# A change to a kernel

A Trainium2 kernel in raw Bass. Each change is traced through the code before it is run; then its result is given, and at the end why.

## The inputs

From the reference program:

~~~python
D_MODEL = 1024
BATCH = 1
SEQ = 512
DEPTH = 1
N_MIXERS = 2
HEAD_DIM = 64
MIX_WIDTH = 3 * D_MODEL // 4
MEM_WIDTH = D_MODEL - MIX_WIDTH
MEM_HEADS = 4
MEM_HEAD_DIM = MEM_WIDTH // MEM_HEADS
MEM_TOKENS = 256
RWKV_HEADS = MIX_WIDTH // HEAD_DIM
DECAY_LORA = 64
ICLR_LORA = 64
GATE_LORA = 128
RWKV_COLS = 3 * MIX_WIDTH + DECAY_LORA + ICLR_LORA + GATE_LORA
RWKV_IN = RWKV_COLS + MEM_WIDTH
DIFF_HEADS = MIX_WIDTH // (2 * HEAD_DIM)
DIFF_IN = 3 * MIX_WIDTH + MEM_WIDTH
D_FF = 4 * D_MODEL
N_RWKV_LAYERS = (DEPTH + N_MIXERS - 1) // N_MIXERS
N_DIFF_LAYERS = DEPTH // N_MIXERS
Q_BLOCK = 128
RMS_EPS = 1e-6
GN_EPS = 64e-5
GRID_W = 64
NA_HEADS = 8
NA_KH_MAX = 8
NA_KW = 16
NA_QCB = NA_KW
NA_SPAN = 2 * NA_KW
SW_HEADS = 8
SW_KV_HEADS = 2
SW_WINDOW = 128
SW_BLOCK = 128
T5_BUCKETS = 32
T5_MAX_DIST = 128
FFN_HIDDEN = -(-8 * D_MODEL // (3 * 256)) * 256
A_W = NA_HEADS * HEAD_DIM
B_QW = SW_HEADS * HEAD_DIM
B_KVW = SW_KV_HEADS * HEAD_DIM
IN_WIDTH = sum(IN_WIDTHS)
def setup_inputs(seed=0):
    out = dict(first_inputs(seed))
    for name, value in second_inputs(seed + 1).items():
        if name != "x":
            out[name + "_2"] = value
    return out
def setup_inputs(seed=0):
    import zlib
    import numpy as np
    out = dict(_drawn_inputs(seed))
    spreads = {}
    factors = {'mem_norm_g': 8.0,
     'mem_q_norm_g': 8.0,
     'mem_k_norm_g': 8.0,
     'rw_w2': 5.353,
     'rw_a0': 3.283,
     'rw_k_k': 2.709,
     'rw_lnx_b': 8.0,
     'norm_mix_2': 5.753,
     'q_norm_a_2': 8.0,
     'k_norm_a_2': 8.0,
     'rpb_a_2': 8.0,
     'q_norm_b_2': 8.0,
     'k_norm_b_2': 8.0,
     'sink_b_2': 8.0,
     't5_table_2': 8.0,
     'norm_ffn_2': 8.0}
    for name, (base, spread) in spreads.items():
        noise = np.random.default_rng([zlib.crc32(name.encode()), seed]).standard_normal(out[name].shape)
        drawn = base * np.exp(spread * noise) if base else spread * noise
        out[name] = jnp.asarray(drawn.astype(out[name].dtype))
    for name, factor in factors.items():
        out[name] = (out[name] * factor).astype(out[name].dtype)
    return out
~~~

## The kernel

This version passes the check below. Parts that the changes do not touch are left out, as marked.

~~~python
import itertools
import numpy as np
import concourse.bass as bass
from concourse import mybir
F = mybir.dt.float32
R = mybir.dt.float32r
ALU = mybir.AluOpType
ACT = mybir.ActivationFunctionType
AXX = mybir.AxisListType.X
# ... lines 10 to 16 stand in the diff
GN_EPS = 64e-5
CONSTS = [("bd64", 128), ("mean", 128), ("ident", 128),
          ("mneg", 128), ("mpos", 128), ("inclneg", 128), ("inclnegs", 64), ("inclpos", 128),
          ("level", 128 * 5), ("level1t", 128), ("scan", 512), ("one", 1), ("rmseps", 1), ("gneps", 1), ("zero", 1)]
VECS = [("gmem", 8), ("gmix", 8), ("gffn", 8), ("mu", 20), ("w0", 6), ("a0", 6), ("kk", 6),
        ("ka", 6), ("rk", 6), ("lng", 6), ("lnb", 6), ("gmix2", 8), ("gffn2", 8), ("mq", 1),
        ("mk", 1), ("qa", 1), ("ka2", 1), ("qb", 1), ("kb", 1), ("sink", 8)]
def offsets(table):
# ... lines 25 to 32 left out
class Engine:
    def __init__(self, sem, in_turn=False):
        self.sem, self.ops, self.n, self.seen, self.in_turn = sem, [], 0, {}, in_turn
    def waits(self, need):
        found = {}
        for t in need:
            if t is None:
                continue
            if isinstance(t, list):
# ... lines 42 to 46 left out
    def put(self, fn, need, sem=None, by=1):
# ... lines 48 to 52 left out
        self.ops.append([w, fn, sem, by])
    def tick(self):
        last = self.ops[-1]
# ... lines 56 to 59 left out
    def step(self, fn, *need):
        self.put(fn, need)
        return self.tick()
    def emit(self, eng):
        for w, fn, sem, by in self.ops:
# ... lines 65 to 67 left out
            if sem is not None:
                ins.then_inc(sem, by)
class Ring:
    def __init__(self, items):
        self.items, self.last, self.i = items, [[] for _ in items], 0
    def take(self):
        k = self.i
        while self.last[k] is None:
            k = (k + 1) % len(self.items)
            assert k != self.i
        self.i = (k + 1) % len(self.items)
        last = self.last[k]
        self.last[k] = None
        return k, self.items[k], last
    def free(self, k, *toks):
        self.last[k] = list(toks)
class Act:
    def __init__(self, hi, lo, n):
        self.hi, self.lo, self.tok = hi, lo, [None] * n
def run(gen):
    for _ in gen:
        pass
def block_program(nc, xT, memT, wts, vecs, cst, w2a2, g2, biasA, biasB, out, units):
# ... lines 91 to 97 left out
    top = [base0]
    def sb(name, shape, dt=F):
        n = 4
        for d in shape[1:]:
            n *= d
        n = (n + 31) // 32 * 32
        t = nc.alloc_sbuf_tensor_at(name, list(shape), dt, offset=top[0])
        top[0] += n
        return t
    def sb_at(name, shape, dt, offset):
        return nc.alloc_sbuf_tensor_at(name, list(shape), dt, offset=offset)
    banks = [nc.alloc_psum_tensor(f"bank{i}", [128, 512], F) for i in range(8)]
    D, M, O, Y = Ring(banks[0:2]), Ring(banks[2:6]), Ring(banks[6:7]), Ring(banks[7:8])
# ... lines 111 to 116 stand in the diff
    NW = 3
    Wraw = Ring([sb(f"Wraw{i}", [128, 1024]) for i in range(NW)])
    Wsp = Ring([(sb(f"Whi{i}", [128, 1024], R), sb(f"Wlo{i}", [128, 1024], R)) for i in range(NW)])
    SQ = None
    def c(name, a=0, n=None):
        o, w = C_AT[name]
        return C[:, o + a:o + a + (w if n is None else n)]
    def v(name, j=0):
        o, w = V_AT[name]
        return V[:, o + j:o + j + 1]
    def mm(o, lhsT, rhs, start, stop, *need):
        pe.put(lambda e: e.matmul(o, lhsT, rhs, start=start, stop=stop, skip_group_check=True), need)
    def transpose(o, i, ident, *need):
        pe.put(lambda e: e.transpose(o, i, ident), need)
    def tt(E, o, a, b, op, *need):
        return E.step(lambda e: e.tensor_tensor(o, a, b, op), *need)
    def stt(o, a, s, b, op0, op1, *need):
        return dve.step(lambda e: e.scalar_tensor_tensor(o, a, s, b, op0, op1), *need)
    def ts(E, o, a, s1, s2, op0, op1, *need):
        if s2 is None:
            return E.step(lambda e: e.tensor_scalar(o, a, s1, None, op0), *need)
        return E.step(lambda e: e.tensor_scalar(o, a, s1, s2, op0, op1), *need)
    def actf(o, a, f, scale, bias, *need):
        if bias is None:
            return act.step(lambda e: e.activation(o, a, f, scale=scale), *need)
        return act.step(lambda e: e.activation(o, a, f, scale=scale, bias=bias), *need)
    def copy(E, o, a, *need):
        if E is act:
            return act.step(lambda e: e.copy(o, a), *need)
        return E.step(lambda e: e.tensor_copy(o, a), *need)
    def recip(o, a, *need):
        return dve.step(lambda e: e.reciprocal(o, a), *need)
    def sigmoid(o, a, half_bias, *need):
        return actf(o, a, ACT.Tanh, 0.5, half_bias, *need)
    n_load = [0]
    def load(o, i, *need):
        s = sem(f"ld{n_load[0]}")
        n_load[0] += 1
        sp.put(lambda e: e.dma_start(o, i), need, s, 16)
        return (s, 16)
    st8 = [sb(f"st8{i}", [128, 8])[:] for i in range(2)]
    small = Ring(st8)
    def split(hi, lo, src, *need):
# ... lines 160 to 167 stand in the diff
    t_vd = [ts(dve, omu, mu_all, -1.0, 1.0, ALU.mult, ALU.add, t_v),
            ts(dve, oka, ka_all, -1.0, 1.0, ALU.mult, ALU.add, t_v)]
    hw0, ha0 = VD[:, 29:35], VD[:, 35:41]
    for half_of, name in ((hw0, "w0"), (ha0, "a0")):
        full = V[:, V_AT[name][0]:V_AT[name][0] + 6]
        t_vd.append(ts(dve, half_of, full, 0.5, None, ALU.mult, None, t_v))
    scaled = {}
    for i, name in enumerate(("mq", "qa", "qb")):
        scaled[name] = VD[:, 26 + i:27 + i]
        t_vd.append(ts(dve, scaled[name], v(name), 0.125, None, ALU.mult, None, t_v))
    class Stream:
# ... lines 179 to 181 left out
        def load_ahead(self, n):
            while len(self.loads) < n:
                u = len(self.loads)
                k, raw, last = Wraw.take()
                width = units[u][1]
                s = self.sems[k]
                sp.put(lambda e, raw=raw, u=u, width=width: e.dma_start(raw[:, 0:width], wts[u, :, 0:width]),
                       [last], s, 16)
                self.loads.append((k, raw, (s, 16 * (u // NW + 1))))
        def advance(self, n_split):
            while len(self.splits) < min(n_split, len(units)):
                self.load_ahead(min(len(self.splits) + NW, len(units)))
# ... lines 194 to 196 left out
                kk, (hi, lo), last = Wsp.take()
                toks = split(hi[:, 0:width], lo[:, 0:width], raw[:, 0:width], tok, last)
                Wraw.free(k, toks)
                self.splits.append((kk, hi, lo, toks))
        def get(self, name):
            u = self.got
            assert units[u][0] == name, (units[u][0], name)
            self.got += 1
            self.advance(u + NW - 1)
            return self.splits[u]
        def free(self, unit, tok):
            Wsp.free(unit[0], tok)
    W = Stream()
    def mm3(o, whi, wlo, xhi, xlo, first, last, *need):
# ... lines 211 to 224 stand in the diff
                flush()
            yield
        t = pe.tick()
        if hold is None:
            W.free(unit, t)
# ... lines 230 to 237 stand in the diff
            hi, lo, x = columns(hi), columns(lo), rows(x)
        h = actf(hi, x, ACT.Copy, v(gname, i), None, tok, t_v, *need)
        a.tok[i] = [h, stt(lo, x, v(gname, i), hi.bitcast(F), ALU.mult, ALU.subtract, h, tok, t_v, *need)]
        return a.tok[i]
    def roots(sq, n, mat, scale, bias, floor, *need):
        k, bank, rel = M.take()
        for j in range(n // 128):
            mm(bank[:, 128 * j:128 * j + 128], sq[:, 128 * j:128 * j + 128], c(mat), True, True, rel,
               list(need), t_c)
        t = pe.tick()
        z, st, last = small.take()
        st = st[:, 0:n // 64]
        one = bank[:, 0:n].rearrange("p (j x) -> p j x", x=64)[:, :, 0:1]
        x = actf(st.unsqueeze(2), one, ACT.Sqrt, scale, bias, t, last)
        M.free(k, x)
        if floor is not None:
            x = ts(dve, st, st, floor, None, ALU.max, None, x)
        x = recip(st, st, x)
        wide = sq[:, 0:n].rearrange("p (j x) -> p j x", x=64)
        d = copy(dve, wide, st.unsqueeze(2).broadcast_to([128, n // 64, 64]), x, t)
        small.free(z, d)
        return st, x, d
    def spread(sq, n, need):
        k, bank, rel = M.take()
        for j in range(n // 128):
            transpose(bank[:, 128 * j:128 * j + 128], sq[:, 128 * j:128 * j + 128], c("ident"), rel, need)
# ... lines 264 to 270 left out
        k, bank, t = spread(sq, n, d)
# ... lines 272 to 275 left out
        for _ in range(8):
            next(g1)
        next(norm)
        for _ in range(3):
# ... lines 280 to 287 left out
    def squares_step(i, x, tok, acc, tmp, last, n=T, by_column=False):
# ... lines 289 to 293 left out
        q, tile, free = tmp.take()
        a = actf(turn(tile[:, 0:n]), x, ACT.Square, 1.0, None, tok, free)
        last = tt(pool, acc[:, 0:n], acc[:, 0:n], tile[:, 0:n], ALU.add, a, last)
# ... lines 297 to 302 left out
    def flush():
        now, pend[:] = pend[:], []
        for f in now:
            f()
    def fence():
        return [e.tick() for e in (pe, dve, act, pool) if e.ops]
    def softmax(bank, n, bias, sink, ring, stats, need):
        q, s, last = ring.take()
# ... lines 311 to 317 left out
        m = dve.step(lambda e: e.tensor_reduce(st[:, 0:1], src, AXX, ALU.max), d, slast)
        if sink is None:
            m = ts(dve, st[:, 1:2], st[:, 0:1], -1.0, None, ALU.mult, None, m)
        else:
            m = ts(dve, st[:, 1:2], st[:, 0:1], sink, -1.0, ALU.max, ALU.mult, m)
        x = act.step(lambda e: e.activation(s, src, ACT.Exp, scale=1.0, bias=st[:, 1:2],
                                            accum_out=st[:, 2:3]), m, last)
        yield [d, x] if bias is None else [d]
        r = x
        if sink is not None:
            y = actf(st[:, 4:5], sink, ACT.Exp, 1.0, st[:, 1:2], m)
            r = tt(dve, st[:, 2:3], st[:, 2:3], st[:, 4:5], ALU.add, x, y)
        r = recip(st[:, 3:4], st[:, 2:3], r)
        r = ts(pool, s, s, st[:, 3:4], None, ALU.mult, None, r)
        stats.free(z, r)
        yield q, s, r
    def pipeline(items):
        items, active = list(items), []
        while items or active:
            if items:
                active.append(items.pop(0))
            for g in list(active):
                if next(g, False) is False:
                    active.remove(g)
            yield
    def rounds(n):
        for _ in range(n):
# ... lines 345 to 352 stand in the diff
    def head_norm(src, rs, dst, need, tmp):
        q, raw, last = tmp.take()
        q2, sq, last2 = tmp.take()
        n = src.shape[1]
        a = tt(dve, raw[:, 0:n], src, rs, ALU.mult, need, last)
        b = actf(sq[:, 0:n], raw[:, 0:n], ACT.Square, 1.0, None, a, last2)
        def rest():
            st, x, d = roots(sq, n, "bd64", 1.0, c("rmseps"), None, b)
# ... lines 361 to 366 left out
            pend.append(then)
        pend.append(rest)
        return [a]
    arena = top[0]
    slab = [sb(f"slab{i}", [128, T]) for i in range(3)]
    WA, GD = sb("WA", [128, T]), sb("GD", [128, T])
    w2s, g2s = sb("w2s", [128, 768]), sb("g2s", [128, 768])
    RS = sb("RS", [128, T])
    ftmp = Ring([sb(f"ftmp{i}", [128, T]) for i in range(2)])
    sg, Pi, ta, kf, kn = (sb(n, [128, T]) for n in ("sg", "Pi", "ta", "kf", "kn"))
    Pp = sb("Pp", [128, NC, 65])
    bonus2 = [sb(f"bonus{i}", [128, T]) for i in range(2)]
    PC2 = [sb(f"PC{i}", [128, NC]) for i in range(2)]
    mst = sb("mst", [128, 16])
    mstats = Ring([mst[:, 4 * i:4 * i + 4] for i in range(4)])
    low = top[0]
    memX = sb("memX", [128, 8, 256])
    memH = Act(sb("memHhi", [128, 8, 256], R), sb("memHlo", [128, 8, 256], R), 8)
    x0 = Ring([sb(f"x0{i}", [128, T]) for i in range(4)])
    acc, accm, RSm = sb("acc", [128, T]), sb("accm", [128, 256]), sb("RSm", [128, 256])
    rsn = sb("rsn", [128, 2])
    uhi, ulo = U_AT[0] + 2048, U_AT[1] + 2048
    qm = sb_at("qm", [128, 2, T], F, uhi)
# ... lines 390 to 407 stand in the diff
    t_m = [load(memX[:, 4 * i:4 * i + 4, :], memT[4 * i:4 * i + 4].rearrange("k p n -> p k n"))
           for i in range(2)]
    t_lora, t_rs = {}, []
    def shift(dst, bank, j, t, *need):
        q, z, last = ftmp.take()
        m = tt(dve, z[:], bank[:], RS[:], ALU.mult, t, last, t_rs)
        a = actf(dst[:], z[:], ACT.Copy, omu[:, j:j + 1], None, m, t_vd, *need)
        d = stt(dst[:, 1:T], z[:, 0:T - 1], v("mu", j), dst[:, 1:T], ALU.mult, ALU.add, a)
        ftmp.free(q, d)
        return m, d
    def wa_epi(bank, t):
        m, d = shift(WA, bank, 18, t)
        t_lora["wa"] = [d, actf(WA[0:64, :], WA[0:64, :], ACT.Tanh, 1.0, None, d)]
        return [m]
    def gd_epi(bank, t):
        m, d = shift(GD, bank, 19, t)
        t_lora["gd"] = actf(GD[:], GD[:], ACT.Sigmoid, 1.0, None, d)
        return [m]
    around(tile_t(("rw", 18), H, range(8), wa_epi), tile_t(("rw", 19), H, range(8), gd_epi),
           inverse_rms(acc[:], last, RS, t_rs))
    t_qm, t_km = [None, None], [None, None]
    def qm_epi(i):
        def epi(bank, t):
            def dst(raw, rs, need):
                t_qm[i] = stt(qm[:, i, :], raw, scaled["mq"], rs, ALU.mult, ALU.mult, need, t_vd)
# ... lines 433 to 436 left out
    def km_epi(i):
        def epi(bank, t):
# ... lines 439 to 444 left out
    def mem_norm():
        last = None
        for i in range(8):
            gained(i, memX[:, i, :], t_m[i // 4], "gmem", memH, 256)
            last = squares_step(i, memX[:, i, :], t_m[i // 4], accm, ftmp, last, 256)
            yield
        tm["sq"] = last
    def mem_projections():
        tm["rs"] = []
        norm = inverse_rms(accm[:], tm["sq"], RSm, tm["rs"], n=256, rsn=rsn[:])
        next(norm)
        yield from tile_t(("rw", 20), H, range(8), qm_epi(0))
        run(norm)
        yield from tile_t(("rw", 21), H, range(8), qm_epi(1))
        for i in range(2):
            yield from tile_t(("memk", i), memH, range(8), km_epi(i), n=256)
        got = [D.take(), D.take()]
        for u in range(2):
            unit = W.get(("memv", u))
            for m in range(2):
                k_, bank, rel = got[m]
                for i in range(4):
                    k = 4 * u + i
                    xh, xl = memH.hi[:, k, 128 * m:128 * m + 128], memH.lo[:, k, 128 * m:128 * m + 128]
                    wh, wl = unit[1][:, 256 * i:256 * i + 256], unit[2][:, 256 * i:256 * i + 256]
                    o = bank[:, 0:256]
                    mm(o, xh, wh, k == 0, False, unit[3], rel, memH.tok[k])
                    mm(o, xh, wl, False, False)
                    mm(o, xl, wh, False, k == 7)
                yield
                flush()
            W.free(unit, pe.tick())
        t = pe.tick()
        for m in range(2):
            t_vm.append(actf(vm[:, m, :], got[m][1][:, 0:256], ACT.Copy, rsn[:, m:m + 1], None, t, tm["rs"]))
            D.free(got[m][0], t_vm[-1])
    t_vm = []
    def transposed(p, n, dst, need, pt_ring_tok):
        k, bank, rel = M.take()
# ... lines 484 to 490 left out
    def mem_head(h):
# ... lines 492 to 507 left out
        yield from pipeline([item(j) for j in range(4)])
        k, bank, rel = M.take()
# ... lines 510 to 514 left out
        hi, lo = Uhi[rows_, 6 + kt, :], Ulo[rows_, 6 + kt, :]
        a = copy(act, hi, bank[rows_, :], t)
        yield
        d = tt(dve, lo, bank[rows_, :], hi.bitcast(F), ALU.subtract, a)
        M.free(k, d)
        U.tok[6 + kt] = [U.tok[6 + kt], a, d]
        yield
    def mem_attention():
        for h in range(4):
            yield from mem_head(h)
    t_slab, slab_free = [None] * 3, [[], [], []]
    def slab_epi(i, j):
        def epi(bank, t):
            m, t_slab[i] = shift(slab[i], bank, j, t, slab_free[i])
            return [m]
        return epi
    def projections(p):
        for i in range(3):
            yield from tile_t(("rw", 6 * i + p), H, range(8), slab_epi(i, 6 * i + p))
    def half(bd, h, c0=0, c1=NC):
        return bd[64 * h:64 * h + 64, c0:c1, 64 * h:64 * h + 64]
    def stk(t, h=None, c0=0, c1=NC):
        w = t.rearrange("p (c x) -> p c x", x=64) if len(t.shape) == 2 else t
        return w[:, c0:c1, :] if h is None else w[64 * h:64 * h + 64, c0:c1, :]
    def bcast(ap, n):
        return ap.unsqueeze(1).broadcast_to([ap.shape[0], n, ap.shape[1]])
# ... lines 541 to 549 stand in the diff
        a = sigmoid(sg[:], b1[:], hw0[:, p:p + 1], t, t_vd, free)
        M.free(k1, a)
        a = ts(pool, sg[:], sg[:], 0.5, 0.5, ALU.mult, ALU.add, a)
        yield
        k1, b1, rel = M.take()
        mm(b1[:], w2s[64:128, 128 * p:128 * p + 128], WA[64:128, :], True, True, rel)
        t = pe.tick()
# ... lines 557 to 614 stand in the diff
    def masked(name, n=4):
        return bcast(c(name), n)
    def products(w, rhs, need, hf, w2=None, rhs2=None, need2=None, chs=None):
        k1, b1, rel = M.take()
        for i in range(4):
            ch = 4 * hf + i
            if chs is not None and ch not in chs:
                continue
            o = b1[:, 128 * i:128 * i + 128]
            mm(o, w[:, ch, :], rhs[:, ch, :], True, w2 is None, rel, need)
            if w2 is not None:
                mm(o, w2[:, ch, :], rhs2[:, ch, :], False, True, need2)
        return k1, b1, pe.tick()
    def transposes(w, need, hf):
        k1, b1, rel = M.take()
        for i in range(4):
            transpose(b1[:, 128 * i:128 * i + 128], w[:, 4 * hf + i, :], c("ident"), rel, need, t_c)
        return k1, b1, pe.tick()
    def pair(p):
# ... lines 634 to 640 stand in the diff
        bk = [tt(pool, half(BDk, h), stk(kf, h), stk(Pi, h), ALU.mult, f_["e2"], f_["f"], t_z, free)
              for h in range(2)]
        ba = [copy(act, half(BDa, h), AR[64 * h:64 * h + 64, :, 0:64], ar[0], t_z, free)
              for h in range(2)]
        bv = [copy(act, half(BDv, h), stk(v_, h), ts_[2], t_z, free) for h in range(2)]
        slab_free[0] = [ar[1], f_["rk"]]
# ... lines 647 to 653 stand in the diff
            c0, c1 = CC[hf]
            done = []
            for o, x, m in ((full, 0, mask), (full2, 64, mask2)):
# ... lines 657 to 663 stand in the diff
            M.free(k1, done)
            return done
        sb1, sk1 = [None] * 2, [None] * 2
        for hf in range(2):
            sb1[hf] = score(BDb, bb, MT, "mneg", RB, "inclneg", BR, hf)
# ... lines 669 to 692 stand in the diff
        for hf in range(2):
            c0, c1 = CC[hf]
            k1, b1, t = transposes(BDv, bv, hf)
            nv[hf] = copy(act, Vn[:, c0:c1, :], chunks(b1), t, free)
            M.free(k1, nv[hf])
            k1, b1, t = transposes(BDk, bk, hf)
            nk[hf] = copy(act, Kn[:, c0:c1, :], chunks(b1), t, free)
            M.free(k1, nk[hf])
            yield
        for hf in range(2):
            c0, c1 = CC[hf]
# ... lines 704 to 709 stand in the diff
            for hf in range(2):
                c0, c1 = CC[hf]
                k1, b1, t = products(MT, Xb, [x[hf], sb1[hf]], hf)
# ... lines 713 to 719 stand in the diff
                    k1, b1, t = products(AK, Vn, [nv[hf], sk1[hf]], hf)
                    gv[hf] = [copy(act, GA[64 * h:64 * h + 64, c0:c1, 0:64],
# ... lines 722 to 748 stand in the diff
            E = act if hf else dve
            uw[hf] = [copy(E, half(w, h, *CC[hf]), chunks(b1)[64 * h:64 * h + 64, :, o:o + 64], t)
                      for w, o in ((U0, 0), (W1, 64)) for h in range(2)]
            M.free(k1, uw[hf])
            yield
        st, PC = [None] * NC, f_["PC"]
        for hf in range(2):
            c0, c1 = CC[hf]
# ... lines 757 to 763 stand in the diff
            yield
        ph = [None] * 2
        for hf in range(2):
            c0, c1 = CC[hf]
            k1, b1, t = products(W1, BR, [uw[hf], nbs[hf]], hf)
            src = chunks(b1)
            ph[hf] = [tt(dve, half(Phi, h, c0, c1), src[64 * h:64 * h + 64, :, 0:64],
                         bcast(c("ident", 64 * h, 64), 4)[64 * h:64 * h + 64], ALU.add, t) for h in range(2)]
            ph[hf] += [tt(dve, half(Rt, h, c0, c1), src[64 * h:64 * h + 64, :, 64:128],
                          AR[64 * h:64 * h + 64, c0:c1, 64:128], ALU.add, t) for h in range(2)]
            M.free(k1, ph[hf])
            yield
        ko, ob, orel = O.take()
        ke = None
        yy = []
        for ch in range(NC):
            if 1 <= ch < NC - 1:
                o = ob[:, 128 * (ch % 4):128 * (ch % 4) + 128]
                mm(o, Phi[:, ch, :], PD[:, ch - 1, :], True, True, orel, st[ch - 1], ph[ch // 4])
                t = pe.tick()
                st[ch] = stt(PD[:, ch, :], o, PC[:, ch:ch + 1], PD[:, ch, :], ALU.mult, ALU.add, t)
            if ch % 4 == 0:
                ke, yb, rel = Y.take()
            o = yb[:, 128 * (ch % 4):128 * (ch % 4) + 128]
            mm(o, U0[:, ch, :], RB[:, ch, :], True, False, rel)
            mm(o, Vn[:, ch, :], RK[:, ch, :], False, ch == 0)
            if ch:
                mm(o, PD[:, ch - 1, :], Rt[:, ch, :], False, True, st[ch - 1], ph[ch // 4])
            if ch % 4 == 3:
                t = pe.tick()
                x_ = [copy(act, stk(y2, h, ch - 3, ch + 1),
                           chunks(yb)[64 * h:64 * h + 64, :, 64 * h:64 * h + 64], t, y2_free[0])
# ... lines 796 to 808 stand in the diff
        mm(b1[:], c("bd64"), y2, True, True, rel, f_["yy"])
        t = pe.tick()
        d = tt(dve, y2, y2, b1[:], ALU.subtract, t)
        M.free(k1, d)
        s = actf(z2, y2, ACT.Square, 1.0, None, d, y2_free[0])
        yield
        yield
        st, x, d = roots(z2, T, "bd64", 1.0, c("gneps"), None, s)
        yield
        yield
        k1, b1, t = spread(z2, T, d)
        x = tt(dve, y2, y2, b1[:], ALU.mult, t)
        M.free(k1, x)
        z_free = t
        x = ts(dve, y2, y2, v("lng", p), v("lnb", p), ALU.mult, ALU.add, x)
        x = tt(pool, y2, y2, f_["bonus"][:], ALU.add, x)
        bonus_free[0] = x
        yield
        k1, b1, rel = M.take()
        mm(b1[:], g2s[:, 128 * p:128 * p + 128], GD[:], True, True, rel, t_g2, t_lora["gd"])
        t = pe.tick()
        x = tt(dve, y2, y2, b1[:], ALU.mult, x, t)
        M.free(k1, x)
        U.tok[p] = split(Uhi[:, p, :], Ulo[:, p, :], y2, x, mem_done)
        y2_free[0] = [x, U.tok[p], z_free]
        yield
    def turns(*gens):
        gens = list(gens)
        while gens:
            for g in list(gens):
                try:
                    next(g)
# ... lines 841 to 874 stand in the diff
            if by_column:
                x, y = rows(x), columns(y)
            d = tt(dve, x, x, y, ALU.add, t, xtok[i])
            xtok[i] = d
            if gname is not None:
                gained(i, X[:, i, :], d, gname, to, T, by_column=gname == "gmix2")
                sqlast[0] = squares_step(i, X[:, i, :], d, accb, tmps, sqlast[0] if i else sq_free[0],
# ... lines 882 to 894 stand in the diff
        gens = list(gens)
        if ahead_of:
            around(gens.pop(0), gens.pop(0), ahead_of.pop())
        for g in gens:
            run(g)
    def ff1_epi(i):
        def epi(bank, t):
            q, tile, last = tmps.take()
            a = stt(tile[:], bank[:], 0.0, RSb[:], ALU.max, ALU.mult, t, t_rs, last)
            d = tt(pool, tile[:], tile[:], tile[:], ALU.mult, a)
            U.tok[i] = split(Uhi[:, i, :], Ulo[:, i, :], tile[:], d)
            tmps.free(q, U.tok[i])
            rs_free[0] = a
            return [a]
        return epi
    for chn in range(4):
        tiles(tile_t(("f1", 8 * chn + i), H, range(8), ff1_epi(i)) for i in range(8))
        for i in range(8):
            run(tile_t(("f2", chn, i), U, range(8), residual(i, "gmix2" if chn == 3 else None, H)))
    t_rs = []
    ahead_of.append(norm_x(t_rs, rsnb[:]))
    qa, ka = sb("qa", [128, 4, T]), sb("ka", [128, 4, T])
    va = [sb(f"va{i}", [128, T]) for i in range(4)]
    vs = [sb(f"vs{i}", [128, T]) for i in range(3)]
    qb, kbr, vb = sb("qb", [128, 4, T]), sb("kbr", [128, 2, T]), sb("vb", [128, 4, 128])
    ga = sb("ga", [128, 4, T])
    gates = [ga[:, i, :] for i in range(4)] + [z[:, i, :] for z in (qa, ka) for i in range(4)]
# ... lines 922 to 928 left out
        r.last = [[old] for _ in r.last]
    sem_bA, sem_bB = [sem("bA0"), sem("bA1")], [sem("bB0"), sem("bB1")]
    tq = {}
    def qk_epi(name, i, dst_tile, gain, by_row):
        def epi(bank, t):
# ... lines 934 to 962 left out
    for j in range(4):
        b = got[j][1]
        outs = [(va[j][:], 0, 128)]
# ... lines 966 to 985 left out
    def gate_epi(i, *need):
        def epi(bank, t):
# ... lines 988 to 994 left out
        q, tile, last = tmps.take()
# ... lines 996 to 999 left out
                transpose(b1[:, 128 * n:128 * n + 128], tile[:, 128 * n:128 * n + 128], c("ident"), rel, a)
# ... lines 1001 to 1012 left out
    def scores_item(q, k, n, bias, sink, need, values, o_of, vneed):
        kk, bank, rel = M.take()
# ... lines 1015 to 1017 left out
        free = next(soft)
# ... lines 1019 to 1028 left out
        nb = n // 128
# ... lines 1030 to 1034 left out
    def attention(make, bias, finish):
        hold, left, toks = {}, [8] * 4, [[] for _ in range(4)]
# ... lines 1037 to 1041 left out
        def item(h, j):
# ... lines 1043 to 1045 left out
            k, tile, bt = bias.now[h]
            for x in make(h, j, tile, bt, o_of):
                if x:
# ... lines 1049 to 1051 left out
                    if not left[hp]:
                        kd, bank, rel = hold[hp]
                        at, hi, lo, src = finish(hp, bank)
# ... lines 1055 to 1060 left out
        yield from pipeline([item(h, j) for h in range(8) for j in range(4)])
    class Biases:
        def __init__(self, ring, sems, src):
            self.ring, self.sems, self.src, self.now, self.reads = ring, sems, src, {}, {}
        def issue(self, h):
            k, tile, last = self.ring.take()
            t = load_on(sp, tile, self.src[h], self.sems[h % 2], h // 2 + 1, last, old)
# ... lines 1068 to 1098 left out
    OY.last = [O.last[0], Y.last[0]]
# ... lines 1100 to 1105 left out
    filler = some_gates(range(4))
# ... lines 1107 to 1109 left out
    def gated_a(i):
        def epi(bank, t):
# ... lines 1112 to 1115 left out
    def branch_a():
        for m in range(4):
            hold = []
            yield from tile_t(("ba", m), U, range(4), gated_a(2 * m), hold=hold)
            yield from tile_t(("ba", m), U, range(4), gated_a(2 * m + 1), j0=4, keep=hold[0])
# ... lines 1121 to 1124 left out
    bB.last = bA.last
# ... lines 1126 to 1128 left out
    filler = side_b()
# ... lines 1130 to 1134 left out
    def both(i):
        def epi(bank, t):
# ... lines 1137 to 1145 left out
    for m in range(4):
        hold = []
# ... lines 1148 to 1155 left out
        q, tile, last = tmps.take()
# ... lines 1157 to 1162 left out
    def up1(i):
        def epi(bank, t):
# ... lines 1165 to 1173 left out
    def final(i):
        r = residual(i)
        def epi(bank, t):
# ... lines 1177 to 1190 left out
    with nc.Block() as block:
        @block.sync
        def _(e):
# ... lines 1194 to 1196 left out
        def _(e):
            pool.emit(e)
        @block.scalar
        def _(e):
            act.emit(e)
        @block.vector
        def _(e):
            dve.emit(e)
        @block.tensor
        def _(e):
# ... lines 1207 to 1249 left out
def t5_buckets():
    rel = np.arange(384)[None, :] - 128 - np.arange(128)[:, None]
    half, exact = 16, 8
# ... lines 1253 to 1338 left out
~~~

## The check

Each version is built for the chip and then run in the instruction-level simulator with its race detector on. The run must end, and the outputs must be finite and agree with the reference within bounds. A version can fail by a data race, a semaphore race, a deadlock, NaN or inf, wrong values, a read of memory that it has not written, or a refusal by the build. The simulator fills memory that was never written with NaN and refuses most reads of bytes that still belong to an earlier tile.

## Change 1, to the kernel above

~~~diff
--- before.py
+++ after.py
@@ -10,7 +10,7 @@
 T = 512
 NP = 6
 NC = 8
-L1, L2, RA, RBB, NM, RR = 2, 2, 1, 3.5, 20, 1
+L1, L2, RA, RBB, NM, R0, RR, RF, RT, RL, G1, G2 = 2, 2, 1, 3.5, 20, 1, 1.2, 0.2, 1, 1, 2, 2
 LEVELS = (1, 2, 4, 8, 16, 32)
 DECAY = 0.6065306597126334
 RMS_EPS = 1e-6
@@ -111,6 +111,7 @@
     C = sb("C", [128, NCST])
     V = sb("V", [128, NVEC])
     VD = sb("VD", [128, NDER])
+    H_AT = top[0]
     Hhi, Hlo = sb("Hhi", [128, 8, T], R), sb("Hlo", [128, 8, T], R)
     U_AT = (top[0], top[0] + 16384)
     Uhi, Ulo = sb("Uhi", [128, 8, T], R), sb("Ulo", [128, 8, T], R)
@@ -160,8 +161,8 @@
         a = copy(act, hi, src, *need)
         b = tt(dve, lo, src, hi.bitcast(F), ALU.subtract, a, *need)
         return [a, b]
-    t_c = load(C[:], cst)
     t_v = load(V[:], vecs)
+    t_c = []
     omu, oka = VD[:, 0:20], VD[:, 20:26]
     mu_all = V[:, V_AT["mu"][0]:V_AT["mu"][0] + 20]
     ka_all = V[:, V_AT["ka"][0]:V_AT["ka"][0] + 6]
@@ -211,14 +212,11 @@
         mm(o, whi, xhi, first, False, *need)
         mm(o, wlo, xhi, False, False)
         mm(o, whi, xlo, False, last)
-    def tile_t(name, a, ks, epi, n=T, j0=0, keep=None, hold=None, bank=None):
+    def tile_t(name, a, ks, epi, n=T, j0=0, keep=None, hold=None, js=None):
         unit = keep if keep is not None else W.get(name)
-        if bank is None:
-            b, bank, rel = D.take()
-        else:
-            b, rel = None, None
+        b, bank, rel = D.take()
         for i, k in enumerate(ks):
-            j = (j0 + i) * 128
+            j = (j0 + (i if js is None else js[i])) * 128
             mm3(bank[:, 0:n], unit[1][:, j:j + 128], unit[2][:, j:j + 128], a.hi[:, k, 0:n],
                 a.lo[:, k, 0:n], i == 0, i == len(ks) - 1, unit[3], rel, a.tok[k])
             if i in (2, 5):
@@ -230,8 +228,7 @@
         else:
             hold.append(unit)
         done = epi(bank, t)
-        if b is not None:
-            D.free(b, done)
+        D.free(b, done)
     def gained(i, x, tok, gname, a, n, *need, by_column=False):
         hi, lo = a.hi[:, i, 0:n], a.lo[:, i, 0:n]
         if by_column:
@@ -345,8 +342,8 @@
             yield
     def weave(main, filler, per):
         due = 0.0
-        for _ in main:
-            due += per
+        for weight in main:
+            due += per * (weight or 1)
             while due >= 1:
                 due -= 1
                 next(filler, None)
@@ -390,18 +387,26 @@
     pTm = Ring([sb_at(f"pTm{i}", [128, 2, T], F, a) for i, a in enumerate((uhi + 4096, ulo))])
     sring = Ring([sb_at(f"ms{i}", [128, 256], F, ulo + 4096 + 1024 * i) for i in range(4)])
     km, vm = (sb_at(n, [128, 2, 256], F, a) for n, a in (("km", uhi + 8192), ("vm", ulo + 8192)))
+    low_end = (nc.sbuf_usable_end - 5 * 4096) // 32 * 32
+    assert top[0] <= low_end, top[0]
+    top[0] = low_end
+    BDb, BDk, BDa, BDv, AR = (sb(n, [128, NC, 128]) for n in ("BDb", "BDk", "BDa", "BDv", "AR"))
+    t_z = [pool.step(lambda e, b=b: e.memset(b[:], 0.0)) for b in (BDb, BDk, BDa, BDv)]
     assert top[0] <= nc.sbuf_usable_end, top[0]
     H, U = Act(Hhi, Hlo, 8), Act(Uhi, Ulo, 8)
-    W.load_ahead(2)
     last = None
     sem_x = [sem(f"x{i}") for i in range(4)]
     for i in range(8):
         q, tile, free = x0.take()
         t_x = load_on(sp, tile[:], xT[i], sem_x[i % 4], i // 4 + 1, free)
+        if i < 2:
+            W.load_ahead(i + 1)
+        if i == 3:
+            t_c.append(load(C[:], cst))
         g = gained(i, tile[:], t_x, "gmix", H, T)
         last = squares_step(i, tile[:], t_x, acc, ftmp, last)
         x0.free(q, g, last)
-        if i == 3:
+        if i == 0:
             W.advance(1)
     W.advance(2)
     t_w2, t_g2 = load(w2s[:], w2a2), load(g2s[:], g2)
@@ -541,9 +546,9 @@
     r_, k_, v_ = slab
     t_one = pool.step(lambda e: e.memset(Pp[:, :, 0:1], 1.0))
     front_free, fr, bonus_free = [[]], {}, [None]
-    def front(p):
+    def rates(p):
         free = front_free[0]
-        bonus, PC = bonus2[p % 2], PC2[p % 2]
+        PC = PC2[p % 2]
         k1, b1, rel = M.take()
         mm(b1[:], w2s[0:64, 128 * p:128 * p + 128], WA[0:64, :], True, True, rel, t_w2, t_lora["wa"])
         t = pe.tick()
@@ -557,58 +562,53 @@
         a2 = sigmoid(ta[:], b1[:], ha0[:, p:p + 1], t, free)
         M.free(k1, a2)
         a2 = ts(pool, ta[:], ta[:], 0.5, 0.5, ALU.mult, ALU.add, a2)
+        yield
         d = dve.step(lambda e: e.tensor_tensor_scan(sg[:], c("scan"), sg[:], 0.0, ALU.mult, ALU.add), a)
+        f = ts(dve, kf[:], ta[:], v("ka", p), oka[:, p:p + 1], ALU.mult, ALU.add, a2, t_vd, free)
+        yield
+        e1 = actf(Pp[:, :, 1:65], stk(sg), ACT.Exp, -DECAY, None, d, t_one, free)
+        e2 = actf(Pi[:], sg[:], ACT.Exp, DECAY, None, d, free)
+        rt.update(f=f, e1=e1, e2=e2, PC=PC, pc=copy(pool, PC[:].unsqueeze(2), Pp[:, :, 64:65], e1, free))
+        yield
+    rt = {}
+    def front(p):
+        free = front_free[0]
+        bonus = bonus2[p % 2]
         q, tm, last = ftmp.take()
         sq = actf(tm[:], k_[:], ACT.Square, v("kk", p), None, t_slab[1], last)
-        yield
-        e1 = actf(Pp[:, :, 1:65], stk(sg), ACT.Exp, -DECAY, None, d, t_one, free)
-        e2 = actf(Pi[:], sg[:], ACT.Exp, DECAY, None, d, free)
-        fr["pc"] = copy(pool, PC[:].unsqueeze(2), Pp[:, :, 64:65], e1, free)
+        f = tt(pool, kf[:], kf[:], k_[:], ALU.mult, rt["f"], t_slab[1])
+        yield from rounds(G1)
         st, x, nrm = roots(tm, T, "bd64", 64.0, None, 1e-12, sq)
-        f = ts(dve, kf[:], ta[:], v("ka", p), oka[:, p:p + 1], ALU.mult, ALU.add, a2, t_vd, free)
-        f = tt(pool, kf[:], kf[:], k_[:], ALU.mult, f, t_slab[1])
-        yield
+        yield from rounds(G2)
         k1, b1, t = spread(tm, T, nrm)
         kkt = stt(kn[:], k_[:], v("kk", p), b1[:], ALU.mult, ALU.mult, t, free)
         M.free(k1, kkt)
         bt = tt(pool, ta[:], ta[:], kn[:], ALU.mult, kkt, f)
         rk = stt(tm[:], r_[:], v("rk", p), kf[:], ALU.mult, ALU.mult, kkt, f, t_slab[0])
-        yield
+        yield from rounds(G2)
         k1, b1, rel = M.take()
         mm(b1[:], c("bd64"), tm[:], True, True, rel, rk)
         t = pe.tick()
         bo = stt(bonus[:], b1[:], 64.0, v_[:], ALU.mult, ALU.mult, t, t_slab[2], free, bonus_free[0])
         M.free(k1, bo)
         ftmp.free(q, t)
-        fr.update(e1=e1, e2=e2, f=f, kkt=kkt, bt=bt, bo=bo, rk=rk, t_slab=list(t_slab), bonus=bonus,
-                  PC=PC)
+        fr.update(rt)
+        fr.update(f=f, kkt=kkt, bt=bt, bo=bo, rk=rk, t_slab=list(t_slab), bonus=bonus)
         yield
     def ahead(p):
+        yield from rates(p)
         yield from projections(p)
         yield from front(p)
-    normed = mem_norm()
-    weave(projections(0), normed, 0.4)
-    run(normed)
-    filler = front(0)
-    weave(mem_projections(), filler, 0.15)
-    run(filler)
-    flush()
-    flush()
-    old = fence()
-    BDb, BDk, BDa, BDv = (sb_at(n, [128, NC, 128], F, low + 4096 * i)
-                          for i, n in enumerate(("BDb", "BDk", "BDa", "BDv")))
-    t_z = [E.step(lambda e, b=b: e.memset(b[:], 0.0), old)
-           for E, b in ((pool, BDb), (pool, BDk), (pool, BDa), (pool, BDv))]
-    top[0] = low + 4 * 4096
+    top[0] = low
     def tile4(name):
         return sb(name, [128, NC, 128])
-    AR = tile4("AR")
     MT, AK, RB, RK, BR, GA = (tile4(n) for n in ("MT", "AK", "RB", "RK", "BR", "GA"))
     Bn, Kn, Vn = (tile4(n) for n in ("Bn", "Kn", "Vn"))
     y2, z2 = sb("y2", [128, T])[:], sb("z2", [128, T])[:]
-    assert top[0] <= nc.sbuf_usable_end, top[0]
+    assert top[0] <= low_end, top[0]
     Xb, T1, Yb, U0, W1, Phi, Rt, PD = BDb, BDk, BDa, BDv, AK, Kn, MT, Bn
     war = [[]]
+    NE = act
     CC = ((0, 4), (4, 8))
     def chunks(bank):
         return bank[:].rearrange("p (c x) -> p c x", x=128)
@@ -634,7 +634,7 @@
         free = war[0]
         f_ = dict(fr)
         ts_ = f_["t_slab"]
-        ar = [tt(dve, AR[:, :, 0:64], stk(kn), Pp[:, :, 0:64], ALU.mult, f_["e1"], f_["kkt"], free, old)]
+        ar = [tt(dve, AR[:, :, 0:64], stk(kn), Pp[:, :, 0:64], ALU.mult, f_["e1"], f_["kkt"], free)]
         bb = [tt(dve, half(BDb, h), stk(ta, h), stk(Pi, h), ALU.mult, f_["e2"], f_["bt"], t_z, free)
               for h in range(2)]
         ar.append(tt(dve, AR[:, :, 64:128], stk(r_), Pp[:, :, 1:65], ALU.mult, ts_[0]))
@@ -647,7 +647,8 @@
         slab_free[1] = [f_["kkt"], f_["f"]]
         slab_free[2] = [bv, f_["bo"]]
         front_free[0] = [ar, bb, bk]
-        yield
+        yield 1
+        free = war[0]
         def score(w, need, full, mask, full2, mask2, keep2, hf):
             k1, b1, t = products(w, AR, [ar, need], hf)
             src = chunks(b1)
@@ -657,7 +658,7 @@
                 s4 = src[:, :, x:x + 64].unsqueeze(2).broadcast_to([128, 4, 2, 64])
                 m4 = c(m).rearrange("p (h x) -> p h x", h=2).unsqueeze(1).broadcast_to([128, 4, 2, 64])
                 o4 = o[:, c0:c1, :].rearrange("p c (h x) -> p c h x", h=2)
-                done.append(tt(dve, o4, s4, m4, ALU.mult, t))
+                done.append(tt(dve, o4, s4, m4, ALU.mult, t, free))
             if keep2 is not None:
                 done.append(tt(dve, keep2[:, c0:c1, 64:128], src[:, :, 64:128], bcast(c(mask2 + "s"), 4),
                                ALU.mult, t))
@@ -669,24 +670,23 @@
             yield
         nbs, na, nv, nk = {}, {}, {}, {}
         nb = {}
+        y, x = [None] * 2, [None] * 2
+        for hf in range(2):
+            c0, c1 = CC[hf]
+            k1, b1, t = transposes(BDa, ba, hf)
+            na[hf] = [copy(act, GA[64 * h:64 * h + 64, c0:c1, 64:128],
+                           chunks(b1)[64 * h:64 * h + 64, :, 64 * h:64 * h + 64], t, free)
+                      for h in range(2)]
+            M.free(k1, na[hf])
+            d = tt(pool, Yb[:, c0:c1, :], MT[:, c0:c1, :], masked("level1t"), ALU.mult, sb1[hf][0], t)
+            y[hf] = tt(pool, Yb[:, c0:c1, :], Yb[:, c0:c1, :], masked("ident"), ALU.add, d)
+            yield
         for hf in range(2):
             c0, c1 = CC[hf]
             k1, b1, t = transposes(BDb, bb, hf)
             nb[hf] = actf(Bn[:, c0:c1, :], chunks(b1), ACT.Copy, -1.0, None, t, free)
             M.free(k1, nb[hf])
-            nbs[hf] = [copy(pool, BR[64 * h:64 * h + 64, c0:c1, 0:64], half(Bn, h, c0, c1), nb[hf], free)
-                       for h in range(2)]
-            k1, b1, t = transposes(BDa, ba, hf)
-            na[hf] = [copy(act, GA[64 * h:64 * h + 64, c0:c1, 64:128],
-                           chunks(b1)[64 * h:64 * h + 64, :, 64 * h:64 * h + 64], t, free)
-                      for h in range(2)]
-            M.free(k1, na[hf])
             yield
-        y, x = [None] * 2, [None] * 2
-        for hf in range(2):
-            c0, c1 = CC[hf]
-            d = tt(pool, Yb[:, c0:c1, :], MT[:, c0:c1, :], masked("level1t"), ALU.mult, sb1[hf][0], t)
-            y[hf] = tt(pool, Yb[:, c0:c1, :], Yb[:, c0:c1, :], masked("ident"), ALU.add, d)
         for hf in range(2):
             sk1[hf] = score(BDk, bk, AK, "mpos", RK, "inclpos", None, hf)
             yield
@@ -704,6 +704,10 @@
             k1, b1, t = transposes(Yb, y[hf], hf)
             x[hf] = copy(act, Xb[:, c0:c1, :], chunks(b1), t)
             M.free(k1, x[hf])
+        for hf in range(2):
+            c0, c1 = CC[hf]
+            nbs[hf] = [copy(NE, BR[64 * h:64 * h + 64, c0:c1, 0:64], half(Bn, h, c0, c1), nb[hf], free)
+                       for h in range(2)]
         gv = [None] * 2
         for l in range(1, len(LEVELS)):
             t1 = [None] * 2
@@ -713,7 +717,7 @@
                 t1[hf] = tt(dve, T1[:, c0:c1, :], chunks(b1), bcast(c("level", 128 * (l - 1), 128), 4),
                             ALU.mult, t)
                 M.free(k1, t1[hf])
-                yield
+                yield RL
             if l == 1:
                 for hf in range(2):
                     c0, c1 = CC[hf]
@@ -722,27 +726,27 @@
                                    chunks(b1)[64 * h:64 * h + 64, :, 64 * h:64 * h + 64], t, free)
                               for h in range(2)]
                     M.free(k1, gv[hf])
-                yield
+                yield RL
             if l < len(LEVELS) - 1:
                 for hf in range(2):
                     c0, c1 = CC[hf]
                     k1, b1, t = products(Yb, T1, [y[hf], t1[hf]], hf)
                     x[hf] = tt(dve, Xb[:, c0:c1, :], chunks(b1), Xb[:, c0:c1, :], ALU.add, t)
                     M.free(k1, x[hf])
-                    yield
+                    yield RL
                 for hf in range(2):
                     c0, c1 = CC[hf]
                     k1, b1, t = transposes(Xb, x[hf], hf)
                     y[hf] = copy(act, Yb[:, c0:c1, :], chunks(b1), t)
                     M.free(k1, y[hf])
-                    yield
+                    yield RL
             else:
                 for hf in range(2):
                     c0, c1 = CC[hf]
                     k1, b1, t = products(T1, Yb, [y[hf], t1[hf]], hf)
                     y[hf] = tt(dve, Yb[:, c0:c1, :], chunks(b1), Yb[:, c0:c1, :], ALU.add, t)
                     M.free(k1, y[hf])
-                    yield
+                    yield RL
         uw = [None] * 2
         for hf in range(2):
             k1, b1, t = products(Yb, GA, [y[hf], gv[hf], na[hf]], hf)
@@ -757,7 +761,7 @@
             n = min(c1, NC - 1) - c0
             k1, b1, t = products(Bn, U0, [nb[hf], uw[hf]], hf, Kn, Vn, nk[hf], range(NC - 1))
             pc = PC[:, c0:c0 + n].unsqueeze(2).broadcast_to([128, n, 128])
-            d = tt(dve, PD[:, c0:c0 + n, :], chunks(b1)[:, 0:n, :], pc, ALU.mult, t, fr_pc, free)
+            d = tt(dve, PD[:, c0:c0 + n, :], chunks(b1)[:, 0:n, :], pc, ALU.mult, t, fr_pc, free, nbs[hf])
             M.free(k1, d)
             for i in range(c0, c0 + n):
                 st[i] = d
@@ -796,13 +800,13 @@
                       for h in range(2)]
                 Y.free(ke, x_)
                 yy.append(x_)
-            yield
+            yield RT
         O.free(ko, st[NC - 2])
         war[0] = [t]
         f_["yy"] = yy
         done_[p] = f_
-    done_, mem_done = {}, []
-    y2_free = [old]
+    done_, mem_done, fr_pc = {}, [], []
+    y2_free = [war]
     def tail(p):
         f_ = done_[p]
         k1, b1, rel = M.take()
@@ -841,34 +845,23 @@
                     yield
                 except StopIteration:
                     gens.remove(g)
+    normed = mem_norm()
+    early = turns(normed, rates(0))
+    weave(projections(0), early, 0.5)
+    run(early)
+    pair0 = pair(0)
+    def front0():
+        yield from front(0)
+        fr_pc.append(fr["pc"])
+        yield next(pair0)
+    filler = front0()
+    weave(mem_projections(), filler, RF)
+    run(filler)
+    flush()
+    flush()
+    war[0] = fence()
     mem_att = mem_attention()
-    for p in range(NP):
-        fr_pc = fr["pc"]
-        gens = []
-        if p == 0:
-            gens.append(itertools.islice(mem_att, NM))
-        if p == 1:
-            gens.append(mem_att)
-        if p == 2:
-            mem_done.append(fence())
-        if p:
-            gens.append(tail(p - 1))
-        if p + 1 < NP:
-            gens.append(ahead(p + 1))
-        filler = turns(*gens)
-        weave(pair(p), filler, RR)
-        run(filler)
-    run(tail(NP - 1))
-    old = fence()
-    top[0] = arena
-    X = sb("X", [128, 8, T])
-    RSb, accb, rsnb = sb("RSb", [128, T]), sb("accb", [128, T]), sb("rsnb", [128, 4])
-    tmps = Ring([sb(f"tmpb{i}", [128, T]) for i in range(4)])
-    xtok = [load(X[:, 4 * i:4 * i + 4, :], xT[4 * i:4 * i + 4].rearrange("k p n -> p k n"), old)
-            for i in range(2)]
-    xtok = [xtok[i // 4] for i in range(8)]
-    tmps.last = [[old] for _ in tmps.last]
-    sqlast = [None]
+    WO = (0, 1, 2, 3, 4, 6, 7, 5)
     def residual(i, gname=None, to=None, by_column=False):
         def epi(bank, t):
             x, y = X[:, i, :], bank[:]
@@ -882,13 +875,45 @@
                                          by_column=gname == "gmix2")
             return [d]
         return epi
+    for p in range(NP):
+        fr_pc[:] = [fr["pc"]]
+        gens = []
+        if p == 0:
+            gens.append(itertools.islice(mem_att, NM))
+        if p == 1:
+            gens.append(mem_att)
+        if p == 2:
+            mem_done.append(fence())
+        if p:
+            gens.append(tail(p - 1))
+        if p + 1 < NP:
+            gens.append(ahead(p + 1))
+        else:
+            X = sb_at("X", [128, 8, T], F, H_AT)
+            xtok = [load(X[:, 4 * i:4 * i + 4, :], xT[4 * i:4 * i + 4].rearrange("k p n -> p k n"), fence())
+                    for i in range(2)]
+            xtok = [xtok[i // 4] for i in range(8)]
+            outs = [tile_t(("wo", i), U, WO, residual(i, "gffn", H), js=WO) for i in range(2)]
+            gens.append(itertools.chain(*(itertools.islice(g, 7) for g in outs)))
+        filler = turns(*gens)
+        weave(pair(p) if p else pair0, filler, RR if p > 1 else R0)
+        run(filler)
+    run(tail(NP - 1))
+    old = fence()
+    top[0] = arena
+    Hhi = sb("Hhi2", [128, 8, T], R)
+    H.hi = Hhi
+    RSb, accb, rsnb = sb("RSb", [128, T]), sb("accb", [128, T]), sb("rsnb", [128, 4])
+    tmps = Ring([sb(f"tmpb{i}", [128, T]) for i in range(4)])
+    tmps.last = [[old] for _ in tmps.last]
+    sqlast = [None]
     sq_free = [old]
     def norm_x(done, rsn=None):
         yield from inverse_rms(accb[:], sqlast[0], RSb, done, rs_free[0], rsn=rsn)
         sq_free[0] = pe.tick()
     rs_free = [old]
     for i in range(8):
-        run(tile_t(("wo", i), U, range(8), residual(i, "gffn", H)))
+        run(outs[i] if i < 2 else tile_t(("wo", i), U, range(8), residual(i, "gffn", H)))
     t_rs = []
     ahead_of = [norm_x(t_rs)]
     def tiles(gens):
~~~

### Trace

1. The diff, in order.
- Constants: `R0, RF, RT, RL, G1, G2` added, `RR` 1.2. These set emission weights.
- `H_AT` records the offset of `Hhi` (8·512·4 = 16384 bytes per partition).
- `t_c` becomes a list, filled at x tile 3.
- `tile_t` loses `bank`, gains `js`. It touches the D ring, banks 0 and 1.
- `weave` takes weights.
- BDb, BDk, BDa, BDv and AR move to the top 20480 bytes. Their memsets come early, and weight loads are reordered.
- `front` is split into `rates` and `front`.
- `pair` reads `war[0]` again after its first yield. The transposes, Yb and BR copies move, and BR copies go to ACT.
- `fr_pc` becomes a list, and the PD write gains `nbs[hf]`.
- `y2_free = [war]`.
- `pair0` is started inside `front0`.
- X moves to `H_AT`. Two `wo` tiles start during pair 5 in the order `WO`.
- `H.hi` moves to `Hhi2` in the arena.

2. Space. From `low`, the setup tiles take memX 8192, memH 16384, x0 8192, acc 2048, accm 1024, RSm 1024 and rsn 32, in all 36896. The later set takes nine tile4 (36864) plus y2 and z2 (4096), in all 40960. With the five high tiles (20480) that is 61440 above `low`. The old layout had four BD, ten tile4 and y2/z2: 16384 + 40960 + 4096 = 61440. The total is unchanged except for up to 31 bytes of rounding in `low_end`. No printed line gives `nc.sbuf_usable_end`, so a 31-byte overrun cannot be excluded by the sum. In the last phase Hhi2 replaces X at 16384 bytes, so that is equal.

3. Does `t_c` as an empty list lose a wait? `t_c.append` runs at i == 3 of the x loop. The first printed users, `roots` and `transpose` in `transposes`, are called afterwards and receive the filled list. `rates(0)` reads `c("scan")` with only `a` as its need. `a` follows a sigmoid on WA, WA comes from `shift`, which waits for `t_rs`, and `inverse_rms` makes that. Its `spread` and `roots` path has PE waiting for the constants. The order is transitive and closes.

4. Early pair 0. `front0` runs `next(pair0)` after `front(0)`, so `fr` is full. The first segment writes only BDb, BDk, BDa, BDv and AR, all above `low_end`, which no setup tile shares. It waits on `t_z`. On resumption `free = war[0]` picks up the fence set just before. The score writes to MT, AK, RB, RK over memX/memH carry `free`. BR's `keep2` write on DVE lacks it, but the preceding DVE `score` write already made that queue wait. Closed.

5. Do `rates(p+1)` writes hit live data? `weave` advances `pair(p)` before any filler, so `front_free[0] = [ar, bb, bk]` is from pair p. The sg, ta, kf, Pp and Pi writes wait for it or follow a writer that did. PC alternates by p % 2. Its reader in pair p−1 is earlier on DVE than `ar` of pair p. Closed. `fr_pc[:] = [fr["pc"]]` is set before `ahead(p+1)` changes `fr`.

6. Pair reorder. `Yb` is BDa. Its first write waits for `t` of the BDa transposes of the same half. `Xb` is BDb, written after `transposes(Yb…)`, later on PE than every BDb read. The BR copy reads Bn. PD is Bn, and its overwrite now waits for `nbs[hf]`. W1×BR waits for `nbs[hf]`. SBUF operands are legal for ACT. Closed.

7. X over Hhi. At p == 5 the load waits for `fence()`, which ticks PE after all projections were emitted (`ahead(5)` ran to its end in round 4). The old reads of Hhi are covered. Later H reads go to `Hhi2`.

8. The early `wo` tiles. Each takes one D bank; pair and tail use M, O and Y. `islice(g, 7)` gives seven steps, so i = 0..6 are k = 0,1,2,3,4,6,7, and k = 5 remains until after `tail(5)`. Weight columns follow `js[i]` = k. The epilogue is not reached early, so `tmps` and `sqlast` exist by then.

9. Is each `a.tok[k]` set when read? `mm3(..., unit[3], rel, a.tok[k])` reads `U.tok[k]` at emission. `U` starts with `self.tok = [None] * n`, and `U.tok[4]` is first set by `tail(4)`. At p = 5, `gens` is `[tail(4), chain(...)]`, and `turns` takes one step of each per round.
- `tail(4)`: step 1 ends after the Square; step 2 is empty; step 3 is `roots`; step 4 is empty; step 5 is `spread` through `bonus_free[0] = x`; step 6 holds `U.tok[p] = split(...)`.
- `tile_t` tile 0: the `yield` stands in the loop after each k. Step 1 is k = 0, step 2 k = 1, step 3 k = 2, step 4 k = 3, step 5 k = 4.
- Round 5: tail reaches its fifth yield, then the tile emits k = 4. The split of U[4] is emitted in round 6.

`weave` rates do not alter this, since both generators advance inside the same `turns`.

10. What the k = 4 matmul reads. The need is `None`, which `waits` skips, so PE reads `Uhi[:, 4, :]` and `Ulo[:, 4, :]` before the values exist. Is it a race with the split? In tail step 6, PE runs the `g2s` matmul after k = 4 on the same queue. `t = pe.tick()` follows, the DVE multiply waits for `t`, and the split waits for that multiply. By the Trainium skill's TensorE page, matmuls complete in program order, so the later write is ordered behind the read. No race there; the read always gets old bytes.

11. Which old bytes? `uhi` is U_AT[0] + 2048, and pTm0 starts at uhi + 4096 with 4096 bytes: that is U_AT[0] + 6144 to 10240. Slot 4 of Uhi is 8192 to 10240, the second half of pTm0. In Ulo, sring starts at U_AT[1] + 6144 with four 1024-byte tiles, covering slots 3 and 4. Memory attention wrote those with finite softmax data and finished under pair 1. `mem_done` is a fence at p == 2. The bytes are written, finite and long settled, so neither NaN nor an unordered write is met. They are raw overlapping allocations at fixed offsets, with no release of a tile.

12. Effect. Output tile 0 of `wo` sums rubbish in place of 128 of its 1024 contraction channels, for every token. The result goes into X[:, 0] and the norm, and so on through both feed-forward stages and the second mixer. Tile 1 begins in round 8 and reaches k = 4 in round 12, after U.tok[4] exists; it is right. Channels k = 6 and 7 were set by memory attention long before.

13. Weighing. The early k = 4 matmul of tile 0 is certain on every schedule, because emission order fixes it. It is ordered against both the old writers and the new one, so it should show as finite wrong values. A report as a read of another tile's bytes is second; a race is third. The other changes close, apart from the 31-byte rounding. The forecast is a version that runs to the end and disagrees with the reference.

Verdict before the run: it gives wrong values (chance of passing: 6 in 100).

### Result

The version read memory that it had not written, or went out of bounds.

~~~text
RuntimeError: Attempt to read data for sbuf tensor Uhi_54 (id: 11) accessed memory that's potentially conflicting with
  - pTm0_100 (line 108, 
~~~

## Trying a fix

Steps 9 to 11 already found it: output tile 0 emits k = 4 in round 5, one round before tail(4) sets U.tok[4]. The message's Uhi_54 is that matmul operand, and pTm0_100 is the earlier tile over slot 4; the message is cut after "line 108".

~~~diff
--- before.py
+++ after.py
@@ -862,5 +862,5 @@
     war[0] = fence()
     mem_att = mem_attention()
-    WO = (0, 1, 2, 3, 4, 6, 7, 5)
+    WO = (0, 1, 2, 3, 6, 7, 4, 5)
     def residual(i, gname=None, to=None, by_column=False):
         def epi(bank, t):
~~~

Channel 4 now falls to i = 6, emitted in round 7, after the split and U.tok[4] of round 6. Channels 6 and 7 are ready since memory attention; 5 stays behind islice(g, 7). The same js selects weight columns, all eight channels remain, and no bank or byte is added. Tile 1 starts later still. What remains is a second fault hidden behind this one, in X over Hhi or the left-out lines; that weighs little. Chance of passing: 86 in 100.

The patched version passed the check.

The run bears out the cause and shows no second fault behind it; the patched version was not run on a chip. The patch cures the fault: channel 4 is read one round after its split. With it the k = 4 matmul of tile 0 takes `U.tok[4]` as its need, where it took `None` before, so it also waits for the split. It gives up no part of the change; both early tiles keep seven steps beside pair 5. Another place to mend is `gens`, where the `wo` steps could follow all of `tail(4)`.

## Why change 1 failed

The check states the rule: the simulator refuses most reads of bytes that still belong to an earlier tile. A `None` token makes no wait, since `waits` skips it, so only the order of emission can see to it that `U.tok[k]` exists when `mm3` takes it. Before the change, every `wo` tile was emitted after `run(tail(NP - 1))`, when all the splits had been emitted.

A chip would be harmed: the code makes the matmul consume old attention data, so output tile 0 comes out wrong.

The trace in hindsight. Step 9 found the early read and step 11 found its bytes, but step 11 closed wrongly on what the checker does with them: "They are raw overlapping allocations at fixed offsets, with no release of a tile." It assumed without checking that the refusal applies only where a tile has been released, so that settled finite bytes could be read under any name. The check attaches no such condition. The printed `sb_at(f"pTm{i}", ...)` is a separate tensor over `Uhi`, and nothing had written slot 4 as `Uhi` since. Step 13 then put this outcome second, behind wrong values, although the refusal comes at the read and the comparison only at the end of the run. The offsets, the round count and the order argument in step 10 recount correctly. The 31-byte rounding left open in step 2 did no harm, since the build went through here and in the patched version.

To carry over. When the emission of a consumer is interleaved with that of its producer, count the generator steps until the producer's token exists. If the read is emitted first, it has no wait for the producer and the order is wrong, whether or not the memory is aliased. To forecast the report, ask under which tensor name those bytes were last written: where they still belong to another tensor, this simulator refuses most reads, and a refused read stops the run before any values are compared.
